# A change to a kernel

A Trainium2 kernel in raw Bass. Each change is traced through the code before it is run; then its result is given, and at the end why.

## The inputs

From the reference program:

~~~python
D_MODEL = 1024
BATCH = 1
SEQ = 256
DEPTH = 2
N_EVEN = (DEPTH + 1) // 2
N_ODD = DEPTH // 2
NORM_EPS = 1e-6
HG_DK = 128
HG_HEADS = D_MODEL // HG_DK
HG_WIDTH = HG_HEADS * HG_DK
HG_CHUNK = 64
SSM_HEADDIM = 64
SSM_HEADS = D_MODEL // SSM_HEADDIM
SSM_WIDTH = SSM_HEADS * SSM_HEADDIM
SSM_GROUPS = 2
SSM_STATE = 128
SSM_CONV = 4
SSM_CHUNK = 64
SSM_XBC = SSM_WIDTH + 2 * SSM_GROUPS * SSM_STATE
IN_SIZES = (HG_WIDTH, HG_WIDTH, HG_WIDTH, HG_WIDTH, SSM_WIDTH, SSM_XBC, SSM_HEADS)
IN_COLS = 4 * HG_WIDTH + SSM_WIDTH + SSM_XBC + SSM_HEADS
MIX_WIDTH = HG_WIDTH + SSM_WIDTH
RW_HEADSIZE = 64
RW_HEADS = D_MODEL // RW_HEADSIZE
RW_DECAY_LORA = 64
RW_AAA_LORA = 64
RW_GATE_LORA = 128
RW_GN_EPS = 64e-5
N_EXPERTS = 16
N_EXPERT_GROUPS = 4
EXPERTS_PER_GROUP = N_EXPERTS // N_EXPERT_GROUPS
TOP_K = 2
D_EXPERT = D_MODEL // 2
kernel_name = "hybrid_hgrn2_ssd_rwkv7_grouped_moe"
~~~

The reference program's inputs, by name, type and shape:

~~~text
x: float32 [1, 256, 1024]
c: float32 [1, 1024]
mod_w: float32 [2, 1024, 6144]
mod_b: float32 [2, 6144]
norm_w: float32 [2, 2, 1024]
hg_lb_logits: float32 [3, 1024]
ev_w_in: float32 [1, 1024, 6672]
ev_hg_norm: float32 [1, 1024]
ev_conv_w: float32 [1, 4, 1536]
ev_conv_b: float32 [1, 1536]
ev_dt_bias: float32 [1, 16]
ev_a_log: float32 [1, 16]
ev_d_skip: float32 [1, 16]
ev_ssm_norm: float32 [1, 1024]
ev_w_out: float32 [1, 2048, 1024]
od_mu: float32 [1, 6, 1024]
od_w_rkv: float32 [1, 3, 1024, 1024]
od_w_dec0: float32 [1, 1024]
od_w_dec1: float32 [1, 1024, 64]
od_w_dec2: float32 [1, 64, 1024]
od_a0: float32 [1, 1024]
od_a1: float32 [1, 1024, 64]
od_a2: float32 [1, 64, 1024]
od_g1: float32 [1, 1024, 128]
od_g2: float32 [1, 128, 1024]
od_k_k: float32 [1, 1024]
od_k_a: float32 [1, 1024]
od_r_k: float32 [1, 16, 64]
od_ln_w: float32 [1, 1024]
od_ln_b: float32 [1, 1024]
od_w_o: float32 [1, 1024, 1024]
router_w: float32 [1024, 16]
router_b: float32 [16]
moe_w1: float32 [2, 16, 1024, 512]
moe_w3: float32 [2, 16, 1024, 512]
moe_w2: float32 [2, 16, 512, 1024]
final_norm_w: float32 [1024]
~~~

## The kernel

This version passes the check below. Parts that the changes do not touch are left out, as marked.

~~~python
from contextlib import ExitStack
import concourse.bass as bass
from concourse import mybir
F32 = mybir.dt.float32
I32 = mybir.dt.int32
ALU = mybir.AluOpType
ACT = mybir.ActivationFunctionType
AX = mybir.AxisListType
P = 128
D = 1024
S = 256
KB = D // P
NT = S // P
LAYERS = 2
# ... lines 15 to 19 left out
TAPS = 4
XBC = D + 2 * GROUPS * P
XBLK = XBC // P
IN_COLS = 4 * D + D + XBC + NH
NE = 16
FF = D // 2
FB = FF // P
MID = P // 2
C = 64
SLOTS = 6
POOL_SLOTS = 10
TAKES = [[(2, 3), (4, 5), (6, 7), (8, 9), (0, 1)], [(4, 5), (0, 1), (6, 7), (8, 9), (2, 3)]]
AHEAD = len(TAKES[0])
DOUBLES = 3 * NE // 2
TILE = 4096
W = 512
E05 = 0.6065306597126334
# ... lines 37 to 42 stand in the diff
        [("mod_b", 96), ("norm_w", 32)],
        [("c", 8), ("final_norm_w", 8), ("hg_lb_logits", 24), ("ev_hg_norm", 8), ("ev_conv_w", 48),
         ("ev_conv_b", 12), ("ev_ssm_norm", 8)],
        [("od_mu", 48), ("od_w_dec0", 8), ("od_a0", 8), ("od_k_k", 8), ("od_k_a", 8), ("od_r_k", 8),
         ("od_ln_w", 8), ("od_ln_b", 8)],
    ]
    at = {}
    for g, rows in enumerate(groups):
        r = 0
        for name, n in rows:
            at[name] = (g, r, n)
            r += n
    return at
VEC = layout_vectors()
def weight_tiles():
    first = [("mod", 0, j) for j in range(MOD_FIRST)]
    for n, j in enumerate((2, 3, 0, 1, 4, 5, 12, 10, 11, 8, 9, 6, 7)):
        first.append(("in", 0, j))
        if MOD_FIRST + n < 12:
            first.append(("mod", 0, MOD_FIRST + n))
    first += [("mod", 1, j) for j in range(12)]
# ... lines 64 to 68 left out
def trunk(nc, t, out):
# ... lines 70 to 74 left out
    for stage in tiles:
        rows = []
        for n, tile in enumerate(stage):
            slot = n % SLOTS
            landed[slot] += n_dma.get(tile[0], 1)
# ... lines 80 to 88 left out
    places = {(s, kind): [n for n, row in enumerate(rows) if row[0][0] == kind]
              for s, rows in enumerate(plan) for kind in {row[0][0] for row in rows}}
# ... lines 91 to 93 left out
    with ExitStack() as ctx:
# ... lines 95 to 99 left out
        bank = [ctx.enter_context(nc.psum_tensor(f"bank{i}", [P, W], F32)) for i in range(8)]
        ring = sb("ring", [P, SLOTS * TILE])
        BUF = KB * S
        XPAD = XBLK * (S + TAPS - 1)
        arena = sb("arena", [P, 12 * BUF + XPAD])
        def buf(i, n=1):
            return arena[:, i * BUF:(i + n) * BUF]
# ... lines 107 to 110 left out
        xpad = arena[:, 12 * BUF:12 * BUF + XPAD].rearrange("p (k s) -> p k s", k=XBLK)
# ... lines 112 to 129 left out
        def col(name, i):
            g, r, n = VEC[name]
            assert i < n
            return vcols[:, g, r + i:r + i + 1]
        def cols(name, a, b):
            g, r, n = VEC[name]
            return vcols[:, g, r + a:r + b]
        modT = sb("modT", [P, LAYERS, 48])
# ... lines 138 to 163 left out
        dve_chain = sem("dve_chain")
# ... lines 165 to 173 left out
        def piece(slot, i):
            return weight_half(slot, i // 4)[:, (i % 4) * W:(i % 4 + 1) * W]
# ... lines 176 to 183 left out
        mod_full = sem("mod_full")
# ... lines 185 to 187 left out
        mod_taken = sem("mod_taken")
# ... lines 189 to 196 left out
        proj_full = sem("proj_full")
        proj_evac = sem("proj_evac")
# ... lines 199 to 224 left out
        conv_done = sem("conv_done")
        conv_silu = sem("conv_silu")
# ... lines 227 to 261 left out
        u_full = sem("u_full")
        u_ready = sem("u_ready")
        ry_full = sem("ry_full")
        ry_ready = sem("ry_ready")
        squares_ready = sem("squares_ready")
        bv_ready = sem("bv_ready")
        og_ready = sem("og_ready")
        shared = {n: sem(f"moe_{n}") for n in ("const_full", "const_evac", "logit_full", "lmax", "lexp", "sel_ready", "rank_full", "tab_ready",
                                               "slots_ready", "slot_full", "rows_ready", "hN_full", "hN_evac")}
        moe_names = ["pick_ready", "gath_full", "hga_ready", "hgb_ready", "w1_done", "w3_done", "silu_done", "hid_ready",
                     "hidT_full", "hidT_ready", "down_half", "y0_ready", "y1_ready", "spread_ready", "scat_done",
                     "chain"]
# ... lines 274 to 283 stand in the diff
        fT = blocks(3)
        eT = [3, 7]
        vN = buf(6).rearrange("p (t d) -> p t d", t=NT)
        scd = buf(8).rearrange("p (t h s) -> p t h s", t=NT, h=KB)
        scx = buf(9)[:, 0:KB * P].rearrange("p (h s) -> p h s", h=KB)
        oa = blocks(2)
        cbm = buf(9)[:, KB * P:KB * P + 6 * P].rearrange("p (g n) -> p g n", g=GROUPS)
        xdt = buf(4).rearrange("p (t d) -> p t d", t=NT)
        NDEC = 5
        dec = buf(7)[:, 0:NDEC * 3 * P].rearrange("p (r n) -> p r n", r=NDEC)
        yT = blocks(5)
# ... lines 295 to 298 left out
        ctmp = scratch[:, 0:2 * S].rearrange("p (u s) -> p u s", u=2)
# ... lines 300 to 326 left out
        def sc(pr, kind, tt, hh):
            return part(pr, kind * 4 + tt * 2 + hh, 1)
        def scro(pr, kind, hh):
            return part(pr, 12 + kind * 2 + hh, 1)
# ... lines 331 to 362 left out
        before = scratch[:, 2 * S + 32:2 * S + 48].rearrange("p (j i) -> p j i", j=4)
# ... lines 364 to 379 left out
        def _(sp):
            def load(tile, slot):
                kind, l, j = tile
                if kind == "mod":
                    srcs = [(w_cols(slot), row_block(t["mod_w"][l])[:, :, j * W:(j + 1) * W])]
                elif kind == "in":
                    srcs = [(w_cols(slot), row_block(t["ev_w_in"][0])[:, :, j * W:(j + 1) * W])]
                elif kind == "out":
                    srcs = [(w_rows(slot), row_block(t["ev_w_out"][0])[:, 4 * j:4 * j + 4, :])]
                elif kind == "rkv":
                    srcs = [(w_cols(slot), row_block(t["od_w_rkv"][0, l])[:, :, j * W:(j + 1) * W])]
                elif kind == "wo":
                    srcs = [(w_rows(slot), row_block(t["od_w_o"][0])[:, 4 * j:4 * j + 4, :])]
                elif kind == "la":
                    wt = weight(slot)
                    srcs = [(wt[:, 0:512].rearrange("p (k n) -> p k n", k=KB), row_block(t["od_w_dec1"][0])),
                            (wt[:, 512:1024].rearrange("p (k n) -> p k n", k=KB), row_block(t["od_a1"][0])),
                            (wt[:, 1024:2048].rearrange("p (k n) -> p k n", k=KB), row_block(t["od_g1"][0]))]
                elif kind == "lb":
                    wt = weight(slot)
                    srcs = [(wt[0:64, 0:D], t["od_w_dec2"][0]), (wt[0:64, D:2 * D], t["od_a2"][0]),
                            (wt[:, 2 * D:3 * D], t["od_g2"][0])]
                for dst, src in srcs:
                    sp.dma_start(dst, src).then_inc(tile_landed[slot], 16)
            def load_small():
                sp.dma_start(dt_bias[:], t["ev_dt_bias"].rearrange("a h -> h a")).then_inc(small_landed, 16)
                sp.dma_start(a_log[:], t["ev_a_log"].rearrange("a h -> h a")).then_inc(small_landed, 16)
                skip = t["ev_d_skip"].rearrange("a (j two) -> two (a j)", two=2)
                for hh in range(2):
                    sp.dma_start(dskip[hh * HEAD:(hh + 1) * HEAD, :],
                                  skip[hh:hh + 1, :].to_broadcast([HEAD, KB])).then_inc(small_landed, 16)
                sp.dma_start(w_dt, row_block(t["ev_w_in"][0])[:, :, IN_COLS - NH:IN_COLS]).then_inc(small_landed, 16)
                sp.dma_start(router_w[:, :, 0:NE], row_block(t["router_w"])).then_inc(small_landed, 16)
                sp.dma_start(router_b[:], t["router_b"].rearrange("(a e) -> a e", a=1).to_broadcast([P, NE])
                              ).then_inc(small_landed, 16)
# ... lines 415 to 421 stand in the diff
                elif kind == "in":
                    sp.wait_ge(proj_full, 2 * at + 2)
                elif kind in ("out", "wo"):
                    sp.wait_ge(tile_used, (USED[0] if l else 0) + at + 1)
                elif kind == "la":
                    sp.wait_ge(lora_full, 3)
                elif kind == "lb":
                    sp.wait_ge(proj_full, FULL_LORA)
                elif kind == "rkv":
                    sp.wait_ge(proj_full, FULL_LORA + 2 * at + 2)
            for l in range((NSUB + 1) // 2):
# ... lines 433 to 455 left out
                def half_load(d, e, h, signal):
                    pair, kind = divmod(d, 3)
                    src = row_block(t[names[kind]][l, 2 * pair + e])
                    src = src[:, :, h * W:(h + 1) * W] if kind == 2 else src[:, 4 * h:4 * h + 4, :]
# ... lines 460 to 493 left out
                for d in range(AHEAD, DOUBLES):
                    pair, kind = divmod(d - AHEAD, 3)
                    if d == AHEAD or kind == 0:
                        done = sp.value_load(tab_i[0:1, NE // 2 + pair + 1:NE // 2 + pair + 2], min_val=1, max_val=NE)
                    if kind == 0:
                        sp.wait_ge(base["w1_done"], done)
                    elif kind == 1:
# ... lines 501 to 509 left out
        def _(pool):
            count = [0]
            def link(ins):
                count[0] += 1
                ins.then_inc(pool_chain, 1)
                pool.wait_ge(pool_chain, count[0])
# ... lines 516 to 554 left out
            pool.memset(xpad[:, :, 0:TAPS - 1], 0.0).then_inc(basics, 1)
# ... lines 556 to 587 left out
            pool.wait_ge(proj_evac, 26 + 12 + 8)
# ... lines 589 to 603 left out
        def _(pe):
# ... lines 605 to 625 left out
            def proj_bank():
                n = full[0]
                if n >= 4:
                    pe.wait_ge(proj_evac, n - 3)
                full[0] += 1
                return bank[n % 4]
            def project_T(slot, src, first=None, between=None):
                for half in range(2):
                    if half and between:
                        between()
# ... lines 636 to 659 left out
            def modulation(m, row_bank):
                _, slot = take(0, places[0, "mod"][m])
                g = mod_group(m)
                a, b = MOD_GROUPS[g]
                i = m - a
                for r in range(2):
                    for c in range(4):
                        k = 4 * r + c
                        mm = pe.matmul(row_bank[32 * c:32 * (c + 1), :], slide[g][:, k, 31 - i:63 - i],
                                       w_cols(slot)[:, k, :], start=(m == a and r == 0), stop=(m == b - 1 and r == 1),
                                       skip_group_check=True)
                mm.then_inc(mod_full, 1)
# ... lines 672 to 684 stand in the diff
            def out_projection(stage, first, n, srcs, ready):
                for j in range(n):
                    ready(j)
                    _, slot = take(stage, first + j)
                    for d in range(KB):
                        for kk in range(4):
                            mm = pe.matmul(bank[d // 2][:, (d % 2) * S:(d % 2 + 1) * S],
                                           w_rows(slot)[:, kk, d * P:(d + 1) * P], srcs(4 * j + kk),
                                           start=(j == 0 and kk == 0 and d % 2 == 0),
                                           stop=(j == n - 1 and kk == 3), skip_group_check=True)
                    mm.then_inc(tile_used, 1)
# ... lines 696 to 711 left out
            for m in range(MOD_FIRST):
                modulation(m, bank[6])
# ... lines 714 to 722 left out
            def diagonal():
                pe.wait_ge(proj_evac, 8)
# ... lines 725 to 748 left out
                        ps = score_bank()
                        for hh in range(4):
                            mm = pe.matmul(ps[:, hh * P:(hh + 1) * P], e[:, 4 * r + hh, 0:P],
                                           e[:, 4 * r + hh, P:S], start=True, stop=True)
                        mm.then_inc(score_full, 1)
            extra = {4: [diagonal, lambda: level_scores(0)], 5: [lambda: level_scores(1)],
                     6: [lambda: level_scores(2)], 7: [lambda: level_scores(3)], 8: [lambda: level_scores(4)],
                     9: [lambda: level_scores(5)], 10: [lambda: level_scores(6)], 11: [lambda: level_scores(7)]}
            for n in range(13):
                (_, _, j), slot = take(0, places[0, "in"][n])
                if n:
# ... lines 760 to 766 stand in the diff
                    for k in range(KB):
                        mm = pe.matmul(bank[7][0:NH, 0:S], w_dt[:, k, :], hT[:, k, :], start=(k == 0),
                                       stop=(k == KB - 1))
                    mm.then_inc(dt_full, 1)
                for f in extra.get(n, []):
                    f()
            pe.wait_ge(score_evac, 20)
            pe.wait_ge(proj_evac, 26)
            pe.wait_ge(mod_taken, 2)
            for u in range(4):
                if u >= 2:
                    pe.wait_ge(o_evac, u - 1)
                elif u == 0:
                    pe.wait_ge(dtz, 1)
                for c in range(2):
                    h = 2 * u + c
                    hs = slice(h * P, (h + 1) * P)
                    o = bank[6 + u % 2]
                    pe.matmul(o[:, c * S:c * S + P], vN[:, 0, hs], scd[:, 0, h, :], start=True, stop=True)
# ... lines 786 to 792 stand in the diff
                    mm = pe.transpose(bank[4][:, (2 * a + tt) * NH:(2 * a + tt + 1) * NH],
                                      dts[:, 3 + a, tt * P:(tt + 1) * P], ident[0:NH, 0:NH])
            mm.then_inc(dtN_full, 1)
            pe.wait_ge(conv_silu, 1)
            pe.wait_ge(o_evac, 4)
            for u in range(4):
                tt, half = u // 2, u % 2
                if u == 3:
                    pe.wait_ge(xdt_ready, 1)
                ps = bank[[5, 6, 7, 5][u]]
                for c in range(4):
# ... lines 804 to 809 stand in the diff
                B = xpad[:, KB + g, TAPS - 1:]
                Cq = xpad[:, KB + GROUPS + g, TAPS - 1:]
                pe.matmul(ps[:, 0:S], B[:, 0:P], Cq[:, 0:S], start=True, stop=True)
                mm = pe.matmul(ps[:, S:S + P], B[:, P:S], Cq[:, P:S], start=True, stop=True)
                mm.then_inc(cb_full, 1)
            pe.wait_ge(dtN_ready, 1)
            pe.wait_ge(xdt_ready, 4)
            for u in range(4):
                if u >= 2:
                    pe.wait_ge(stat_ln, u - 1)
                for c in range(2):
                    mm = pe.matmul(bank[4 + u % 2][:, c * S:(c + 1) * S], ones[:, 0:P], fT[:, 2 * u + c, :],
# ... lines 822 to 841 left out
            for h in range(NH + 3):
                if h < NH:
                    decay_row(h)
                    modulation_step()
# ... lines 846 to 855 left out
            pe.wait_ge(mod_taken, 3)
            out_projection(0, places[0, "out"][0], 4, lambda i: oa[:, i, :] if i < KB else yT[:, i - KB, :],
                           lambda j: pe.wait_ge(oa_ready, 1) if j == 0 else pe.wait_ge(ob_ready, 1))
            def moe(l, k):
                m = M[l]
                for kk in range(KB):
                    pe.matmul(bank[4][:, 0:NE], modT[:, l, 3 * KB + kk:3 * KB + kk + 1].to_broadcast([P, P]),
# ... lines 863 to 926 left out
                def block_of_pair(g, pair):
                    def use(kind, half):
                        slots, counts = doubles[l][3 * pair + kind]
                        if 3 * pair + kind >= AHEAD:
# ... lines 931 to 981 left out
            if NSUB >= 3:
# ... lines 983 to 1011 left out
                def key_lengths(u):
                    pe.wait_ge(proj_evac, FULL_LORA + u + 1)
# ... lines 1014 to 1035 left out
                def rkv(n, j, between=None):
# ... lines 1037 to 1039 left out
                    else:
                        project_T(slot, mixed[(3 + n) % 2], between=between)
# ... lines 1042 to 1140 left out
                def outputs(pr):
                    def step(cols, keys, scores, first, last):
                        for hh in range(2):
                            o = bank[4 + pr % 2][hh * HEAD:(hh + 1) * HEAD, 2 * P:4 * P]
                            mm = pe.matmul(o[:, cols], keys(hh), scores(hh), start=first, stop=last)
# ... lines 1146 to 1176 left out
                pe.wait_ge(proj_evac, FULL_LORA + 12)
# ... lines 1178 to 1253 left out
        def _(act):
            count = [0]
            def link(ins):
                count[0] += 1
                ins.then_inc(act_chain, 1)
                act.wait_ge(act_chain, count[0])
# ... lines 1260 to 1269 left out
            act.activation(csilu[:], cols("c", 0, KB), ACT.Silu)
            act.wait_ge(basics, 1)
            act.activation(slide[0][:, :, 31], cols("c", 0, KB), ACT.Silu).then_inc(csilu_ready, 1)
            act.wait_ge(basics, 1)
            def mod_evac(g, row_bank):
                act.wait_ge(mod_full, MOD_GROUPS[g][1])
# ... lines 1276 to 1298 left out
            def norm_shift(k):
                if k < NSUB:
                    l, f = k // 2, k % 2
                    for b in range(KB):
                        act.wait_ge(scaled, 4 * k + b // 2 + 1)
                        ins = act.activation(hT[:, b, :], hT[:, b, :], ACT.Identity,
                                             bias=modT[:, l, 3 * f * KB + b:3 * f * KB + b + 1])
# ... lines 1306 to 1324 left out
            def evacuate(dst, func=ACT.Copy, **kw):
                n = evac[0]
                act.wait_ge(proj_full, n + 1)
                act.activation(dst, bank[n % 4][:], func, **kw).then_inc(proj_evac, 1)
# ... lines 1329 to 1333 left out
            for u in range(4):
                n = evac[0]
                act.wait_ge(proj_full, n + 1)
                act.activation(fT[:, 2 * u:2 * u + 2, :].rearrange("p k s -> p (k s)"), bank[n % 4][:],
                               ACT.Sigmoid).then_inc(proj_evac, 1)
# ... lines 1339 to 1347 left out
            def evac_v(j):
                for tt in range(NT):
                    evacuate(vN[:, tt, j * W:(j + 1) * W])
            def evac_xbc(first):
                for u in range(2):
# ... lines 1353 to 1356 left out
                    act.activation(xpad[:, b:b + 2, TAPS - 1:],
                                   bank[n % 4][:].rearrange("p (k s) -> p k s", k=2), ACT.Copy).then_inc(proj_evac, 1)
# ... lines 1359 to 1366 left out
            evac_xbc(0)
            level_exp(4)
            evac_xbc(4)
            level_exp(5)
            act.wait_ge(dtz, 1)
            link(act.activation(dts[:, 1, :], dts[:, 0, :], ACT.Abs))
            act.wait_ge(small_landed, 16 * 7)
            act.activation(a_neg[:], a_log[:], ACT.Exp).then_inc(start_exp, 1)
            link(act.activation(dts[:, 1, :], dts[:, 1, :], ACT.Exp, scale=-1.0))
            act.activation(dts[:, 2, :], dts[:, 1, :], ACT.Ln, bias=1.0).then_inc(dtln, 1)
            evac_T(zT, 0, ACT.Silu)
# ... lines 1378 to 1383 stand in the diff
            act.wait_ge(proj_evac, 26)
            for u in range(4):
                act.wait_ge(o_full, u + 1)
# ... lines 1387 to 1394 stand in the diff
            inverse_roots(pairs_of(3), 0)
            for h in range(NH):
                act.wait_ge(dec_diff, h + 1)
                act.activation(dec[:, h % NDEC, :], dec[:, h % NDEC, :], ACT.Exp).then_inc(dec_exp, 1)
                if h == 10:
                    mod_evac(1, bank[0])
            act.wait_ge(y_ready, KB)
            act.wait_ge(oa_ready, 1)
            act.activation(fT[:, :, :], yT[:, :, :], ACT.Square).then_inc(squares_ready, 1)
            act.wait_ge(stat_full, 5)
            logarithm(scratch[:, 0:2 * S], bank[4][:], 1.0 / (4 * P), eps_col[:, 0:1])
            inverse_roots([scratch[:, 0:2 * S]], 4)
            def moe(l, k):
# ... lines 1408 to 1411 left out
                def expert_shift(q):
                    act.wait_ge(scaled, 4 * k + q + 1)
                    for b in (2 * q, 2 * q + 1):
                        ins = act.activation(hT[:, b, :], hT[:, b, :], ACT.Identity, scale=gain[:, l, 1, b:b + 1],
                                             bias=modT[:, l, 3 * KB + b:3 * KB + b + 1])
# ... lines 1417 to 1423 left out
                for u in range(4):
                    half, tt = u // 2, u % 2
                    act.wait_ge(m["hN_full"], 4 * l + u + 1)
                    act.activation(hN[:, tt, half * W:(half + 1) * W], bank[HN_BANK[u]][:], ACT.Copy).then_inc(m["hN_evac"], 1)
# ... lines 1428 to 1440 left out
                with act.Fori(0, total) as g:
                    act.wait_ge(m["w1_done"], g + 1)
                    act.activation(hsil, bank[4][:], ACT.Silu).then_inc(m["silu_done"], 1)
# ... lines 1444 to 1450 left out
                    act.activation(ymoe[:, 0:W], bank[5][:], ACT.Copy).then_inc(m["y0_ready"], 1)
            if NSUB >= 2:
                moe(0, 1)
            if NSUB >= 3:
                norm(2)
                lora_func = [ACT.Tanh, ACT.Copy, ACT.Sigmoid]
                for i, (dst, bias) in enumerate(((sgT, "od_w_dec0"), (aT, "od_a0"), (ggT, None))):
# ... lines 1458 to 1460 left out
                    for u in range(4):
# ... lines 1462 to 1466 left out
                        else:
                            for c in range(2):
                                b = 2 * u + c
                                ins = act.activation(dst[:, b, :], bank[n % 4][:, c * S:(c + 1) * S], ACT.Sigmoid,
                                                     bias=col(bias, b))
                        ins.then_inc(proj_evac, 1)
# ... lines 1473 to 1480 left out
                def evac_keys(u):
# ... lines 1482 to 1486 left out
                    for c in range(2):
                        b = 2 * u + c
                        act.activation(kkT[:, b, :], bank[n % 4][:, c * S:(c + 1) * S], ACT.Copy,
                                       scale=col("od_k_k", b))
                        ins = act.activation(blocks(5)[:, b, :], bank[n % 4][:, c * S:(c + 1) * S], ACT.Square,
                                             scale=col("od_k_k", b))
                    ins.then_inc(proj_evac, 1)
# ... lines 1494 to 1595 left out
        def _(dve):
            count = [0]
            def link(ins):
                count[0] += 1
                ins.then_inc(dve_chain, 1)
                dve.wait_ge(dve_chain, count[0])
            tt_ = dve.tensor_tensor
            ts_ = dve.tensor_scalar
            stt = dve.scalar_tensor_tensor
# ... lines 1605 to 1608 left out
            dve.tensor_copy(vcols[:, 0:3:2, :], bank[5][:, 0:3 * P].rearrange("p (g r) -> p g r", g=3)[:, 0:3:2, :]
                            ).then_inc(vec_cols, 1)
            dve.wait_ge(vec_cols, 2)
            lg = cols("hg_lb_logits", 0, 3 * KB).rearrange("p (r k) -> p r k", r=3)
            link(tt_(lbm[:], lg[:, 0, :], lg[:, 1, :], ALU.max))
            link(tt_(lbm[:], lbm[:], lg[:, 2, :], ALU.max))
            tt_(lbe[:], lg, lbm[:].unsqueeze(1).to_broadcast([P, 3, KB]), ALU.subtract).then_inc(vec_cols, 1)
            def modulation(l, a, b, cols_bank):
                by_chunk = lambda x: x.rearrange("p (j q) -> p j q", q=4)
                return tt_(by_chunk(modT[:, l, a:b]),
                           cols_bank[:, 0:4 * NE].rearrange("p (q j) -> p j q", q=4)[:, 0:(b - a) // 4, :],
# ... lines 1620 to 1628 stand in the diff
                    if k < KB - 1:
                        link(ins)
                ins.then_inc(mod_summed, 1)
            def mod_take(l, a, b):
                c = 48 * l + a
                return tt_(modT[:, l, a:b], bank[6][:, c:c + b - a], cols("mod_b", c, c + b - a), ALU.add)
            def gains(l, f):
                link(ts_(gain[:, l, f, :], modT[:, l, (3 * f + 1) * KB:(3 * f + 2) * KB], 1.0, None, ALU.add))
                link(tt_(gain[:, l, f, :], gain[:, l, f, :], cols("norm_w", (2 * l + f) * KB, (2 * l + f + 1) * KB),
                         ALU.mult))
            def norm_rstd_step(k):
                dve.wait_ge(root_ready, 2 * k + 2)
            def norm(k):
                if k:
                    norm_rstd_step(k)
                for b in range(KB):
                    g = col("final_norm_w", b) if k == NSUB else gain[:, k // 2, k % 2, b:b + 1]
                    ins = stt(hT[:, b, :], xT[:, b, :], g, norm_rstd, ALU.mult, ALU.mult)
# ... lines 1647 to 1652 left out
            def residual(k):
                l, f = k // 2, k % 2
                for b in range(KB):
                    gt = modT[:, l, (3 * f + 2) * KB + b:(3 * f + 2) * KB + b + 1]
                    ins = stt(xT[:, b, :], bank[b // 2][:, (b % 2) * S:(b % 2 + 1) * S], gt, xT[:, b, :],
# ... lines 1658 to 1660 left out
            norm_rstd_step(0)
            dve.wait_ge(mod_cols, 1)
            modulation(0, 0, 4 * MOD_FIRST, bank[5]).then_inc(mod_taken, 1)
            dve.wait_ge(mod_taken, 1)
            gains(0, 0)
            dve.wait_ge(xT_evac, 4)
            norm(0)
            dve.wait_ge(start_exp, 1)
            link(tt_(lbm[:], lbe[:, 0, :], lbe[:, 1, :], ALU.add))
            link(tt_(lbm[:], lbm[:], lbe[:, 2, :], ALU.add))
            link(dve.reciprocal(lbm[:], lbm[:]))
# ... lines 1672 to 1677 stand in the diff
            link(ins)
            ts_(kT[:, :, :], fT[:, :, :], -1.0, 1.0, ALU.mult, ALU.add).then_inc(k_ready, 1)
            dve.wait_ge(basics, 2)
            dve.wait_ge(logf_ready, 1)
            for b in range(KB):
                ins = dve.tensor_tensor_scan(bT[:, b, :], ones[:, 0:S], fT[:, b, :], 0.0, ALU.mult, ALU.add)
            ins.then_inc(b_ready, 1)
            dve.wait_ge(b_ready, 1)
            def level_diff(i):
                h = (HALVES + [P])[i]
                e = buf(eT[i % 2]).rearrange("p (b two h) -> p b two h", two=2, h=h)
# ... lines 1689 to 1693 left out
            def level_mult(i):
# ... lines 1695 to 1697 left out
                dve.wait_ge(el_exp, i + 1)
                dve.wait_ge(proj_evac, 8)
                tt_(e[:, :, 1, :], e[:, :, 1, :], q[:, :, 1, :], ALU.mult).then_inc(eq_ready, 1)
            def level_take(i):
                h = HALVES[i]
                for tt in range(NT):
                    m = 4 + 2 * i + tt
                    dve.wait_ge(score_full, m + 1)
                    src = bank[4 + m % 2][:].rearrange("p (u s) -> p u s", s=64)
                    dst = scd[:, tt, :, :].rearrange("p u (b two h) -> p u b two h", two=2, h=h)[:, :, :, 1, :]
                    mk = level[:, i, :].rearrange("p (b two h) -> p b two h", two=2, h=h)[:, :, 1, :]
# ... lines 1709 to 1717 stand in the diff
                    m = 2 * r + tt
                    dve.wait_ge(score_full, m + 1)
                    tt_(scd[:, tt, 4 * r:4 * r + 4, :], bank[4 + m % 2][:].rearrange("p (u s) -> p u s", u=4),
                        ident[:].unsqueeze(1).to_broadcast([P, 4, P]), ALU.mult).then_inc(score_evac, 1)
# ... lines 1722 to 1729 stand in the diff
                    level_diff(i + 2)
                if i == 5:
                    dve.wait_ge(dt_full, 1)
                    dve.wait_ge(small_landed, 16 * 7)
                    ts_(dts[:, 0, :], bank[7][0:NH, 0:S], dt_bias[:], None, ALU.add).then_inc(dtz, 1)
                if i == 6:
                    dve.wait_ge(start_exp, 2)
                    dve.wait_ge(dtln, 1)
                    link(stt(dts[:, 3, :], dts[:, 0, :], 0.0, dts[:, 2, :], ALU.max, ALU.add))
                    link(ts_(dts[:, 2, :], dts[:, 3, :], a_neg[:], -1.0, ALU.mult, ALU.mult))
                    dve.tensor_tensor_scan(dts[:, 4, :], ones[0:NH, 0:S], dts[:, 2, :], 0.0, ALU.mult,
                                           ALU.add).then_inc(dt_ready, 1)
            for r in range(2):
                m = 18 + r
                dve.wait_ge(score_full, m + 1)
                dve.tensor_copy(scx[:, 4 * r:4 * r + 4, :].rearrange("p u s -> p (u s)"),
                                bank[4 + m % 2][:]).then_inc(score_evac, 1)
            dve.wait_ge(mod_full, MOD_DVE)
# ... lines 1748 to 1762 stand in the diff
            for u in range(4):
                tt, half = u // 2, u % 2
                dve.wait_ge(xs_full, u + 1)
                tt_(xdt[:, tt, half * W:(half + 1) * W].rearrange("p (h n) -> p h n", n=HEAD),
                    bank[[5, 6, 7, 5][u]][:].rearrange("p (h n) -> p h n", n=HEAD),
                    dtN[:, 0, tt, 8 * half:8 * half + 8].unsqueeze(2).to_broadcast([P, 8, HEAD]),
                    ALU.mult).then_inc(xdt_ready, 1)
            for g in range(GROUPS):
                dve.wait_ge(cb_full, g + 1)
                ps = bank[6 + g]
                tt_(cbm[:, g, 0:P], ps[:, 0:P], causal[:], ALU.mult)
                tt_(cbm[:, g, 2 * P:3 * P], ps[:, S:S + P], causal[:], ALU.mult)
                dve.tensor_copy(cbm[:, g, P:S], ps[:, P:S]).then_inc(cb_ready, 1)
            dve.wait_ge(proj_evac, 26)
            for u in range(4):
                dve.wait_ge(stat_rstd, u + 1)
                for h in (2 * u, 2 * u + 1):
                    ins = stt(oa[:, h, :], oa[:, h, :], col("ev_hg_norm", h), fT[:, h, :], ALU.mult, ALU.mult)
# ... lines 1781 to 1786 stand in the diff
                    dve.wait_ge(y_full, h - NDEC + 1)
                row = bank[4 + h % 2]
                dd = dec[:, h % NDEC, :]
                ts_(dd[:, 0:S], row[:, 0:S], dtN[:, 1, 0, h:h + 1], 0.0, ALU.subtract, ALU.min)
                ts_(dd[:, S:S + P], row[:, P:S], dtN[:, 1, 1, h:h + 1], 0.0, ALU.subtract,
                    ALU.min).then_inc(dec_diff, 1)
            def decay_mult(h):
                dve.wait_ge(dec_exp, h + 1)
                dd = dec[:, h % NDEC, :]
                tt_(dd, dd, cbm[:, h // 8, :], ALU.mult).then_inc(dec_mat, 1)
            def ssd_out(pr):
                dve.wait_ge(y_full, 2 * pr + 2)
                link(stt(yT[:, pr, :], xpad[:, pr, TAPS - 1:], dskip[:, pr:pr + 1], bank[6 + pr % 2][:, 0:S],
                         ALU.mult, ALU.add))
                tt_(yT[:, pr, :], yT[:, pr, :], zT[:, pr, :], ALU.mult).then_inc(y_ready, 1)
            dve.wait_ge(cb_ready, 2)
            for h in range(NH + 4):
                if h < NH:
                    decay_diff(h)
                if 1 <= h <= NH:
                    decay_mult(h - 1)
                if h == NH + 1:
                    dve.wait_ge(dve_chain, normed)
                    tt_(buf(2), buf(2), buf(10), ALU.mult).then_inc(oa_ready, 1)
# ... lines 1811 to 1817 stand in the diff
            dve.wait_ge(stat_rstd, 5)
            for b in range(KB):
                g = b // 4
                ins = stt(yT[:, b, :], yT[:, b, :], col("ev_ssm_norm", b), scratch[:, g * S:(g + 1) * S],
                          ALU.mult, ALU.mult)
            ins.then_inc(ob_ready, 1)
            router_gain(0)
            dve.wait_ge(tile_used, USED[0])
            residual(0)
            def beaten(dst, vals, n, tmp):
                d, c = (x.rearrange("p (n j i) -> p n j i", j=4, i=4) for x in tmp)
                link(tt_(d, vals.unsqueeze(2).to_broadcast([P, n, 4, 4]), vals.unsqueeze(3).to_broadcast([P, n, 4, 4]),
                         ALU.subtract))
                link(stt(c, d, 0.0, before.unsqueeze(1).to_broadcast([P, n, 4, 4]), ALU.is_equal, ALU.mult))
                link(stt(c, d, 0.0, c, ALU.is_gt, ALU.add))
                link(dve.tensor_reduce(dst, c, AX.X, ALU.add))
            def moe(l, k):
# ... lines 1835 to 1838 left out
                dve.memset(ymoe[:, 0:W], 0.0).then_inc(m["y0_ready"], 1)
                dve.memset(ymoe[:, W:D], 0.0).then_inc(m["y1_ready"], 1)
# ... lines 1841 to 1843 left out
                for where, low in ((slice(0, 2 * NE), -0.6), (slice(2 * NE, 3 * NE), -0.05)):
                    ts_(limits[:, where, :], tie4[:].unsqueeze(1).to_broadcast([P, where.stop - where.start, 4]),
# ... lines 1846 to 1849 left out
                for tt in range(NT):
                    ins = stt(small(0)[:, tt * NE:(tt + 1) * NE], bank[5][:, tt * NE:(tt + 1) * NE],
# ... lines 1852 to 1858 left out
                link(stt(small(5), small(2), 1.5, small(1), ALU.is_lt, ALU.mult))
# ... lines 1860 to 1864 left out
                link(ts_(lost, lost, 0.5, None, ALU.is_lt))
                chosen = lost.unsqueeze(2).to_broadcast([P, 8, 4])
                stt(v8(8), v8(2), 1.5, chosen, ALU.is_lt, ALU.mult).then_inc(m["sel_ready"], 1)
                stt(v8(3), v8(2), 0.5, chosen, ALU.is_lt, ALU.mult)
                link(stt(v8(4), v8(2), 1.0, chosen, ALU.is_equal, ALU.mult))
# ... lines 1870 to 1887 left out
                stt(small(6), level_of[:, 0:2 * NE], float(C), rank, ALU.mult, ALU.add)
# ... lines 1889 to 1891 left out
                link(ts_(base2[:, :, 0], base2[:, :, 1], -0.5, None, ALU.add))
                pairs = small(6).rearrange("p (t n) -> p t n", t=NT)
                link(stt(pairs, small(23)[:, 0:NE].unsqueeze(1).to_broadcast([P, NT, NE]), float(P), pairs,
# ... lines 1895 to 1899 left out
                def pick_step(wait_for):
                    for tt in range(NT):
                        ins = ts_(pick2[:, tt, :], iota[:], tok4[:, tt, 1:2], None, ALU.is_equal)
                    wait_for(ins)
                    for tt in range(NT):
                        ins = stt(pick[:, tt, :], iota[:], tok4[:, tt, 0:1], pick2[:, tt, :], ALU.is_equal, ALU.add)
# ... lines 1906 to 1913 left out
                link(ts_(tok4[:, :, 0:2], tok4[:, :, 0:2], -float(P), None, ALU.add))
# ... lines 1915 to 1921 left out
                link(ts_(tok4[:, :, 0:2], tok4[:, :, 0:2], -float(P), None, ALU.add))
                steps = 4
                with dve.Fori(0, total) as g:
# ... lines 1925 to 1934 left out
                    after(ts_(tok4[:, :, 0:2], tok4[:, :, 0:2], -float(P), None, ALU.add), 1)
                    stt(spread2, rows4[:, 1, :], pcol[:], rows4[:, 3, :], ALU.is_equal, ALU.mult)
                    dve.wait_ge(m["scat_done"], g + 2)
                    after(stt(spread, rows4[:, 0, :], pcol[:], rows4[:, 2, :], ALU.is_equal, ALU.mult), 2)
                    tt_(spread, spread, spread2, ALU.add).then_inc(m["spread_ready"], 1)
                    after(ts_(pcol[:], pcol[:], float(P), None, ALU.add), 3)
                    dve.wait_ge(m["down_half"], g * 2 + 2)
                    dve.tensor_copy(ymoe[:, W:D], bank[6][:]).then_inc(m["y1_ready"], 1)
# ... lines 1943 to 1946 left out
            if NSUB >= 3:
                norm(2)
                omka = beta[:, 0:KB]
                link(ts_(omka, cols("od_k_a", 0, KB), -1.0, 1.0, ALU.mult, ALU.add))
                tt_(rkh[:], halves[:].unsqueeze(1).to_broadcast([P, KB, 2]),
                    cols("od_r_k", 0, KB).unsqueeze(2).to_broadcast([P, KB, 2]), ALU.mult)
                def mix(n):
                    i = (3, 4, 5, 1, 0, 2)[n]
                    for b in range(KB):
                        if n == 0 and b % 2 == 0:
                            tt_(xx[:, b:b + 2, 1:S], hT[:, b:b + 2, 0:S - 1], hT[:, b:b + 2, 1:S], ALU.subtract)
                            link(ts_(xx[:, b:b + 2, 0:1], hT[:, b:b + 2, 0:1], -1.0, None, ALU.mult))
                        ins = stt(mixed[n % 2][:, b, :], xx[:, b, :], col("od_mu", i * KB + b), hT[:, b, :],
# ... lines 1960 to 1976 left out
                dve.wait_ge(proj_evac, 26 + 4)
# ... lines 1978 to 1986 left out
                dve.wait_ge(proj_evac, 26 + 8)
                for b in range(KB):
                    ins = ts_(buf(7)[:, b * S:(b + 1) * S], aT[:, b, :], col("od_k_a", b), omka[:, b:b + 1],
# ... lines 1990 to 1994 left out
                def key_max(u):
                    dve.wait_ge(stat_full, 5 + u + 1)
                    ts_(rinv[u % 2], bank[4 + u][:], 1e-24, None, ALU.max).then_inc(kk_max, 1)
                def key_scale(u):
                    v = slice(2 * u * S, (2 * u + 2) * S)
                    dve.wait_ge(proj_evac, 26 + 12 + u + 1)
# ... lines 2001 to 2080 left out
                def take_mean(u):
# ... lines 2082 to 2084 left out
                    stt(v, four(bank[MEAN_BANK[u]][:]), -1.0 / HEAD, v, ALU.mult, ALU.add).then_inc(mean_used, 1)
# ... lines 2086 to 2100 left out
                dve.wait_ge(proj_evac, 26 + 12 + 12)
# ... lines 2102 to 2111 left out
                for half in range(2):
                    for u in (2 * half, 2 * half + 1):
                        dve.wait_ge(stat_rstd, 9 + u + 1)
                        for b in (2 * u, 2 * u + 1):
                            ins = stt(by_tile(4)[:, b, :, :], oR[:, b, :, :], col("od_ln_w", b),
# ... lines 2117 to 2119 left out
                    for b in range(4 * half, 4 * half + 4):
                        ins = stt(og[:, b, :], og[:, b, :], col("od_ln_b", b),
# ... lines 2122 to 2131 left out
INPUTS = ["x", "c", "mod_w", "mod_b", "norm_w", "hg_lb_logits", "ev_w_in", "ev_hg_norm", "ev_conv_w", "ev_conv_b",
# ... lines 2133 to 2135 left out
def kernel(**inputs):
# ... lines 2137 to 2141 left out
    for name in INPUTS:
        a = np.ascontiguousarray(inputs[name])
        arrays[f"in_{name}"] = a
        args[name] = nc.dram_tensor(f"in_{name}", a.shape, mybir.dt.from_np(a.dtype), kind="ExternalInput").ap()
    out = nc.dram_tensor("out_0", (1, S, D), F32, kind="ExternalOutput").ap()
# ... lines 2147 to 2149 left out
~~~

## The check

Each version is built for the chip and then run in the instruction-level simulator with its race detector on. The run must end, and the outputs must be finite and agree with the reference within bounds. A version can fail by a data race, a semaphore race, a deadlock, NaN or inf, wrong values, a read of memory that it has not written, or a refusal by the build. The simulator fills memory that was never written with NaN and refuses most reads of bytes that still belong to an earlier tile.

## Change 1, to the kernel above

~~~diff
--- before.py
+++ after.py
@@ -37,6 +37,7 @@
 HALVES = [1, 2, 4, 8, 16, 32, 64]
 MOD_FIRST = 4
 MOD_DVE = 12
+MOD_LATE = 16
 NSUB = 4
 def layout_vectors():
     groups = [
@@ -274,10 +275,13 @@
         M = [dict(shared, **{n: sem(f"m{l}_{n}") for n in moe_names}) for l in range(LAYERS)]
         mod_rows = [buf(10)[:, 0:W], buf(1)[:, 0:W]]
         slide = [buf(i)[:, 2 * W:2 * W + KB * 63].rearrange("p (k n) -> p k n", k=KB) for i in (10, 1)]
-        MOD_GROUPS = ((0, MOD_FIRST), (MOD_DVE, 24))
+        MOD_GROUPS = ((0, MOD_FIRST), (MOD_LATE, 24))
         def mod_group(m):
             return [g for g, (a, b) in enumerate(MOD_GROUPS) if a <= m < b][0]
-        mod_acc = [buf(10)[:, i * W:(i + 1) * W] for i in (0, 1, 3, 2)]
+        mod_acc_early = [buf(10)[:, i * W:(i + 1) * W] for i in (0, 1, 3, 2)]
+        mod_acc_late = [buf(7)[:, i * W:(i + 1) * W] for i in range(4)]
+        def mod_acc(m):
+            return (mod_acc_early if m < MOD_DVE else mod_acc_late)[m % 4]
         def mod_slot(m):
             return plan[0][places[0, "mod"][m]][1:]
         qT, kT, bT, zT, gT = blocks(2), blocks(4), blocks(5), blocks(11), blocks(10)
@@ -415,7 +419,7 @@
             def wait_used(l, n):
                 kind, l_mod, j = plan[l][n][0]
                 at = places[l, kind].index(n)
-                if kind == "mod" and MOD_FIRST <= 12 * l_mod + j < MOD_DVE:
+                if kind == "mod" and MOD_FIRST <= 12 * l_mod + j < MOD_LATE:
                     sp.wait_ge(mod_summed, 12 * l_mod + j + 1 - MOD_FIRST)
                 elif kind == "mod":
                     sp.wait_ge(mod_full, 12 * l_mod + j + 1)
@@ -672,13 +676,14 @@
             def mod_direct(m):
                 pe.wait_ge(mod_summed, m - MOD_FIRST + 1)
                 for q in range(4):
-                    mm = pe.matmul(bank[6][:, 4 * m + q:4 * m + q + 1], mod_acc[m % 4][:, q * P:(q + 1) * P],
+                    mm = pe.matmul(bank[6 if m < MOD_DVE else 1][:, 4 * m + q:4 * m + q + 1],
+                                   mod_acc(m)[:, q * P:(q + 1) * P],
                                    ones[:, 0:1], start=True, stop=True)
                 mm.then_inc(mod_full, 1)
-            mod_next = [MOD_DVE]
+            mod_next = [MOD_LATE]
             def modulation_step():
                 if mod_next[0] < 24:
-                    if mod_next[0] == 12:
+                    if mod_next[0] == MOD_LATE:
                         pe.wait_ge(basics, 3)
                     modulation(mod_next[0], bank[0])
                     mod_next[0] += 1
@@ -760,7 +765,7 @@
                     mm = (project_N if j in (4, 5) else project_T)(slot, hT)
                 else:
                     mm = project_T(slot, hT, 0)
-                for m in {4: (4, 5), 5: (6,), **{n: (n + 1,) for n in range(6, 11)}}.get(n, ()):
+                for m in {4: (4, 5), 5: (6, 7), 6: (8, 9), 7: (10,), 8: (11,)}.get(n, ()):
                     mod_direct(m)
                 if n == 8:
                     pe.wait_ge(small_landed, 16 * 7)
@@ -786,7 +791,6 @@
                     pe.matmul(o[:, c * S + P:(c + 1) * S], vN[:, 0, hs], scx[:, h, :], start=True, stop=False)
                     mm = pe.matmul(o[:, c * S + P:(c + 1) * S], vN[:, 1, hs], scd[:, 1, h, :], start=False, stop=True)
                 mm.then_inc(o_full, 1)
-                modulation_step()
             pe.wait_ge(dt_ready, 1)
             for a in range(2):
                 for tt in range(NT):
@@ -804,6 +808,8 @@
                     mm = pe.transpose(ps[:, c * P:(c + 1) * P],
                                       xpad[:, 4 * half + c, TAPS - 1 + tt * P:TAPS - 1 + (tt + 1) * P], ident[:])
                 mm.then_inc(xs_full, 1)
+            for m in range(MOD_DVE, MOD_LATE):
+                mod_direct(m)
             pe.wait_ge(xdt_ready, 3)
             for g in range(GROUPS):
                 ps = bank[6 + g]
@@ -1378,6 +1384,8 @@
             level_exp(6)
             evac_T(zT, 4, ACT.Silu)
             level_exp(7)
+            act.wait_ge(conv_done, XBLK)
+            act.activation(xpad[:, :, TAPS - 1:], xpad[:, :, TAPS - 1:], ACT.Silu).then_inc(conv_silu, 1)
             act.wait_ge(mod_full, MOD_DVE)
             evac_T(gT, 0, ACT.Silu)
             evac_T(gT, 4, ACT.Silu)
@@ -1387,8 +1395,6 @@
                 dst = lambda x: x[:, 2 * u:2 * u + 2, :].rearrange("p k s -> p (k s)")
                 act.activation(dst(oa), bank[6 + u % 2][:], ACT.Copy)
                 act.activation(dst(fT), bank[6 + u % 2][:], ACT.Square).then_inc(o_evac, 1)
-            act.wait_ge(conv_done, XBLK)
-            act.activation(xpad[:, :, TAPS - 1:], xpad[:, :, TAPS - 1:], ACT.Silu).then_inc(conv_silu, 1)
             for u in range(4):
                 act.wait_ge(stat_full, u + 1)
                 logarithm(pairs_of(3)[u], bank[4 + u % 2][:], 1.0 / P, eps_col[:, 0:1])
@@ -1620,9 +1626,10 @@
                            by_chunk(cols("mod_b", 48 * l + a, 48 * l + b)), ALU.add)
             def mod_sum(m):
                 slot, count = mod_slot(m)
-                acc = mod_acc[m % 4]
+                acc = mod_acc(m)
                 dve.wait_ge(tile_landed[slot], 16 * count)
-                dve.wait_ge(mod_full, max(MOD_FIRST, m - 3))
+                if m < MOD_DVE:
+                    dve.wait_ge(mod_full, max(MOD_FIRST, m - 3))
                 link(ts_(acc, w_cols(slot)[:, 0, :], csilu[:, 0:1], None, ALU.mult))
                 for k in range(1, KB):
                     ins = stt(acc, w_cols(slot)[:, k, :], csilu[:, k:k + 1], acc, ALU.mult, ALU.add)
@@ -1672,6 +1679,7 @@
             link(tt_(lb[:], lbe[:, 1, :], lbm[:], ALU.mult))
             link(ts_(oml[:], lb[:], -1.0, 1.0, ALU.mult, ALU.add))
             mod_sum(MOD_FIRST)
+            mod_sum(MOD_FIRST + 1)
             dve.wait_ge(proj_evac, 4)
             for b in range(KB):
                 ins = ts_(fT[:, b, :], fT[:, b, :], oml[:, b:b + 1], lb[:, b:b + 1], ALU.mult, ALU.add)
@@ -1709,9 +1717,19 @@
                     ins = dve.copy_predicated(dst, mk.unsqueeze(1).to_broadcast([P, KB, 64 // h, h]).bitcast(I32),
                                               src.rearrange("p u (b h) -> p u b h", h=h))
                     ins.then_inc(score_evac, 1)
+            def conv(b):
+                dve.wait_ge(proj_evac, 14 if b >= KB else 16 if b < 4 else 18)
+                tmp = ctmp[:, b % 2, :]
+                wt = lambda j: col("ev_conv_w", j * XBLK + b)
+                link(ts_(tmp, xpad[:, b, 0:S], wt(0), col("ev_conv_b", b), ALU.mult, ALU.add))
+                for j in range(1, TAPS - 1):
+                    link(stt(tmp, xpad[:, b, j:j + S], wt(j), tmp, ALU.mult, ALU.add))
+                stt(xpad[:, b, TAPS - 1:], xpad[:, b, TAPS - 1:], wt(TAPS - 1), tmp, ALU.mult,
+                    ALU.add).then_inc(conv_done, 1)
+            between = {3: (8, 9, 10), 4: (11, 0, 1), 5: (2, 3), 6: (4, 5, 6, 7)}
             level_diff(0)
             level_diff(1)
-            for m in range(5, 7):
+            for m in range(6, 9):
                 mod_sum(m)
             for r in range(2):
                 for tt in range(NT):
@@ -1722,8 +1740,10 @@
             dve.wait_ge(score_evac, 4)
             for i in range(8):
                 level_mult(i)
-                for m in range(7 + i, min(8 + i, MOD_DVE)):
+                for m in range(9 + i, min(10 + i, MOD_DVE)):
                     mod_sum(m)
+                for b in between.get(i, ()):
+                    conv(b)
                 if i < 7:
                     level_take(i)
                 if i + 2 < 8:
@@ -1748,15 +1768,8 @@
             mod_take(0, 4 * MOD_FIRST, 48).then_inc(mod_taken, 1)
             dve.wait_ge(mod_taken, 2)
             gains(0, 1)
-            dve.wait_ge(proj_evac, 18)
-            for b in range(XBLK):
-                tmp = ctmp[:, b % 2, :]
-                wt = lambda j: col("ev_conv_w", j * XBLK + b)
-                link(ts_(tmp, xpad[:, b, 0:S], wt(0), col("ev_conv_b", b), ALU.mult, ALU.add))
-                for j in range(1, TAPS - 1):
-                    link(stt(tmp, xpad[:, b, j:j + S], wt(j), tmp, ALU.mult, ALU.add))
-                stt(xpad[:, b, TAPS - 1:], xpad[:, b, TAPS - 1:], wt(TAPS - 1), tmp, ALU.mult,
-                    ALU.add).then_inc(conv_done, 1)
+            for m in range(MOD_DVE, MOD_LATE):
+                mod_sum(m)
             dve.wait_ge(dtN_full, 1)
             dve.tensor_copy(dtN[:].rearrange("p a t h -> p (a t h)"), bank[4][:, 0:4 * NH]).then_inc(dtN_ready, 1)
             dve.wait_ge(dtN_ready, 1)
@@ -1781,6 +1794,7 @@
             count[0] += 1
             ins.then_inc(dve_chain, 1)
             normed = count[0]
+            dve.wait_ge(mod_full, MOD_LATE)
             def decay_diff(h):
                 dve.wait_ge(row_full, h + 1)
                 if h >= NDEC:
@@ -1811,7 +1825,10 @@
                 if h >= 4 and h % 2 == 1:
                     ssd_out((h - 4) // 2)
             dve.wait_ge(mod_cols, 2)
-            modulation(1, 0, 48, bank[2]).then_inc(mod_taken, 1)
+            modulation(1, 4 * MOD_LATE - 48, 48, bank[2])
+            dve.wait_ge(mod_full, MOD_LATE)
+            tt_(modT[:, 1, 0:4 * MOD_LATE - 48], bank[1][:, 48:4 * MOD_LATE], cols("mod_b", 48, 4 * MOD_LATE),
+                ALU.add).then_inc(mod_taken, 1)
             dve.wait_ge(mod_taken, 3)
             gains(1, 0)
             gains(1, 1)
~~~

### Trace

1. Hunks in order.
- MOD_LATE = 16 is added.
- MOD_GROUPS[1] becomes (16, 24). `mod_acc` becomes a function: buf(10) for m < 12, buf(7) quarters for later m.
- SP `wait_used`: tiles 4..15 wait `mod_summed`.
- PE `mod_direct`: m ≥ 12 goes to bank[1]; `modulation_step` starts at 16.
- PE schedule of `mod_direct`: n=4: 4,5; n=5: 6,7; n=6: 8,9; n=7: 10; n=8: 11.
- `modulation_step()` leaves the o loop; `mod_direct` 12..15 follow the xs transposes.
- ACT: the xpad Silu moves ahead of the gT evacuations.
- DVE `mod_sum`: no `mod_full` wait for m ≥ 12; sum 5 is earlier.
- DVE: `conv(b)` runs inside the level loop; sums 6..8 precede the diagonal; sums 12..15 replace the old convolution.
- DVE: wait `mod_full` 16 before decay; layer 1 modulation is read from bank[2] and bank[1].

2. Counts. `mod_full` rises by 4 (slide), 8 (m 4..11), 4 (m 12..15) and 8 (m 16..23), giving 24. ACT's `mod_evac(1, bank[0])` waits for 24. The decay loop steps at h=0..7 supply 16..23, and ACT waits only at h=10. `mod_direct(12)` waits `mod_summed` 9, the ninth sum; m=15 waits 12. SP for l_mod=1, j=0 waits 12+0+1-4 = 9, the same. All agree.

3. Slots. With SLOTS=6 the order is mod0..3 at 0..3, in0 4, mod4 5, in1 6, mod5 7, up to mod11 19, in8..in12 20..24, mod12..23 at 25..36. mod5 (7) follows mod1. mod8 (13) follows mod5, summed early. mod9 (15) follows mod6; mod10 (17) follows mod7; mod11 (19) follows mod8. mod12 (25) follows mod11's sum; mod13..15 follow in8..in10. mod18 (31) follows mod12's sum; mod22 (35) follows mod16, `mod_full` 17. Nothing waits on a later tile in the same slot.

4. Can PE and DVE stall each other? Sum 8 needs `mod_full` 5, from `mod_direct(4)` at PE n=4, before `diagonal`; it needs only sum 4. PE's projection there needs ACT evacuations 5 and 6. Level differences 0 and 1 precede sum 6, so ACT's first exponentials are not starved. Sum 9 (i=0) needs 6, from m=5 at n=4. Sum 10 (i=1) needs 7, from m=6 at n=5; PE gets there after `level_scores(0)`, which needs `level_mult(0)` and the diagonal's evacuation, both earlier on DVE. Sum 11 (i=2) needs 8, also at n=5. PE n=6 needs sums 8 and 9, n=7 sum 10, n=8 sum 11, and each comes before DVE waits on a later score. For i ≥ 3, `range(9 + i, min(10 + i, 12))` is empty. No cycle.

5. buf(10) reuse. Offsets for m=4..7 are 0, W, 3W, 2W. slide[0] covers 2W..2W+504, ending at 1528, below 3W=1536. m=7 covers it only after `mod_full` 4. m=8 overwrites m=4 after `mod_full` 5. The gT write into buf(10) waits `mod_full` 12. Closed.

6. Convolution inputs. The tile order is 2,3,0,1,4,5,12,10,11, two evacuations each, so blocks 8..11 are done at 14, 0..3 at 16, 4..7 at 18. `14 if b >= KB else 16 if b < 4 else 18` matches. `between` names 8,9,10 / 11,0,1 / 2,3 / 4..7: twelve blocks, so `conv_done` reaches 12. The parity of `ctmp[:, b % 2, :]` still alternates in that order, with links within each block.

7. Can those waits block? At i=3, `level_mult(3)` has passed `level_exp(3)`. Evacuation 14 precedes `evac_xbc(0)`, itself ahead of `level_exp(4)`; PE n=6 needs only `level_scores(1)` and older. At i=4, `level_mult(4)` already implies evacuation 16. At i=6, `level_mult(6)` implies 18. ACT's `conv_done` wait follows `level_exp(7)`, while DVE's i=6 convolutions need nothing of ACT after `level_exp(6)`. It closes.

8. Is the xpad padding zeroed before the earlier read? Pool's memset increments `basics`; DVE has passed `basics` 2. The numbering is in lines left out. The removed o-loop step took PE's `basics` 3 wait with it, but the old convolution did not wait on that loop, so it could not have been its cover. A similar question holds for `causal`, read after `cb_full`: formerly PE had passed `basics` 3 by then, now it has not. Where Pool writes `causal` is left out, so this stays a small open risk. Other views of `scratch` during the level loop are likewise unseen.

9. Silu. PE reads xpad only after `conv_silu` 1, and still has its own `o_evac` 4 wait, so the squares in fT do not rest on the old position. DVE's `ssd_out` reads xpad after `y_full`, downstream of PE's wait.

10. buf(7). The late sums fill all 4*512 = 2048 columns, the same bytes as `eT[1]`. Last readers are `level_scores(7)`, scores 18 and 19. DVE waits `score_full` 19 and 20 in the scx loop before the sums, so those reads have ended. Afterwards `dec` takes 1920 columns; `dve.wait_ge(mod_full, MOD_LATE)` holds `decay_diff(0)` until `mod_direct(15)` has read its accumulator. The quarters are distinct, so no `mod_full` wait is needed between them.

11. bank[1]. Columns 4*12..4*15+3 are 48..63, exactly `bank[1][:, 48:4 * MOD_LATE]`. PE has waited `proj_evac` 26, so ACT no longer reads the bank. Every matmul has start=True and accumulates with nothing; the Trainium skill's PSUM page says `first_mm` clears bits and not data, so the earlier columns survive. Printed decay and output work uses banks 4..7, modulation bank 0, transposed columns bank 2. `out_projection` waits `mod_taken` 3, after DVE's read.

12. Values. Group 1 has rows i=0..7; start is at m=16, stop at m=23; each matmul writes 32 rows, so no row is unwritten. `modulation(1, 16, 48, bank[2])` takes 8 chunks into modT columns 16..47 with mod_b 64..95; bank[1] fills columns 0..15 with mod_b 48..63. One PSUM input each. The first op carries no increment, but the later op's `mod_taken` follows it on VectorE, a strict FIFO by the skill's PSUM page, and `gains` waits for that.

13. PE and DVE around the late sums: PE reaches dtN after `mod_taken` 2, which DVE gives before sum 12. PE's u=3 wait on `xdt_ready` 1 precedes `mod_direct(12)`, and DVE's xdt does not need that matmul. No cycle.

14. The riskiest new access is the late accumulator in buf(7), closed by `score_full` 20 before it and `mod_full` 16 after it. What remains is the unseen `basics` numbering and unseen aliases. The forecast is a pass.

Verdict before the run: it passes the check (chance of passing: 82 in 100).

### Result

The version passed the check. It also gave the right result on a Trainium2 chip.

## Why change 1 passed

A near version failed with a data race:

~~~text
RaceCondition: Single-core race (core 0)
WRITE(arena) without proper synchronization with prior op WRITE(arena) which is Activation instruction #78, but this WRITE is only synchronized with Activation instructions through #76.
Prior Instruction I-5477 : ACT Activation wait:S[proj_full]>=23 out=[dt.float32@arena_set+20480:[[27684, 128], [1, 512]]] in=[dt.float32@bank2_set:[[512, 128], [1, 512]], 0, 1, 0] func=ActivationFunctionType.Silu  update:S[proj_evac]++1
[cut]
~~~

From that version to this one:

~~~diff
--- before.py
+++ after.py
@@ -279,5 +279,8 @@
         def mod_group(m):
             return [g for g, (a, b) in enumerate(MOD_GROUPS) if a <= m < b][0]
-        mod_acc = [buf(10)[:, i * W:(i + 1) * W] for i in (0, 1, 3, 2)]
+        mod_acc_early = [buf(10)[:, i * W:(i + 1) * W] for i in (0, 1, 3, 2)]
+        mod_acc_late = [buf(7)[:, i * W:(i + 1) * W] for i in range(4)]
+        def mod_acc(m):
+            return (mod_acc_early if m < MOD_DVE else mod_acc_late)[m % 4]
         def mod_slot(m):
             return plan[0][places[0, "mod"][m]][1:]
@@ -675,5 +678,5 @@
                 for q in range(4):
                     mm = pe.matmul(bank[6 if m < MOD_DVE else 1][:, 4 * m + q:4 * m + q + 1],
-                                   mod_acc[m % 4][:, q * P:(q + 1) * P],
+                                   mod_acc(m)[:, q * P:(q + 1) * P],
                                    ones[:, 0:1], start=True, stop=True)
                 mm.then_inc(mod_full, 1)
@@ -1624,7 +1627,8 @@
             def mod_sum(m):
                 slot, count = mod_slot(m)
-                acc = mod_acc[m % 4]
+                acc = mod_acc(m)
                 dve.wait_ge(tile_landed[slot], 16 * count)
-                dve.wait_ge(mod_full, max(MOD_FIRST, m - 3))
+                if m < MOD_DVE:
+                    dve.wait_ge(mod_full, max(MOD_FIRST, m - 3))
                 link(ts_(acc, w_cols(slot)[:, 0, :], csilu[:, 0:1], None, ALU.mult))
                 for k in range(1, KB):
@@ -1791,4 +1795,5 @@
             ins.then_inc(dve_chain, 1)
             normed = count[0]
+            dve.wait_ge(mod_full, MOD_LATE)
             def decay_diff(h):
                 dve.wait_ge(row_full, h + 1)
~~~

The easiest break is where the late column sums live. `blocks(10)` is gT, and ACT fills it from `evac_T(gT, 0, ACT.Silu)` on, after `mod_full` 12. The accumulators for m = 4..11 share those bytes safely, because PE has read them all by then. Sums 12..15 come later, so `mod_acc` sends them to buf(7).

The near version kept all sums in buf(10). I-5477 writes arena column 20480 = 10 * 2048, width 512, from bank 2 after `proj_full` 23: the first gT evacuation. The message says the other write was ordered only through Activation instruction #76, and this one is #78. The cut hides that writer; it is likely `mod_sum(12)`, offset 0. Its `mod_full` wait, 9, orders PE's reads and not ACT's write. The rule, that two engines' writes to the same bytes need an ordering wait, comes from the message.

In buf(7) the last earlier readers are the level 7 scores. DVE waits `score_full` 19 and 20 in the scx loop before these sums. `dve.wait_ge(mod_full, MOD_LATE)` holds `decay_diff(0)` until PE has read the accumulators. The before kernel had no late sums.

The trace in hindsight. Step 10 decided it: `score_full` 20 before the late sums and `mod_full` 16 after them. It does not say why buf(10) would fail, though step 5 has gT's write there. 

Step 8 left open the `basics` numbering, the writer of `causal` and aliases of `scratch`. The pass shows no fault from them in the simulator, and the separate chip run gave the right result; the left-out lines stay unread. Step 7's order of evacuation 14 before `evac_xbc(0)` also rested partly on left-out lines.

To carry over. When accumulations move later in a kernel that reuses arena buffers, check which engine next writes the old buffer, and that the new one has a wait after its last reader and another before its next writer.
